# Start-up of the expert stage reordered: a priming gather on GpSimd, and earlier gate, weight-split and token-turn steps on ScalarE, VectorE and TensorE

A Trainium2 kernel in raw Bass, reviewed for correctness before it was run.

## The reference

~~~python
import jax, jax.numpy as jnp
from jax import lax
import numpy as np
D_MODEL = 1024
BATCH = 1
SEQ = 1024
DEPTH = 2
N_META = 16
CONV_CH = 512
CONV_K = 31
ATT_HEADS = 8
HEAD_DIM = 64
ATT_WIDTH = ATT_HEADS * HEAD_DIM
IDX_HEADS = 8
IDX_DIM = 64
TOPK_MAX = 256
Q_BLOCK = 128
ROPE_THETA = 10000.0
AB_SPLIT_WIDTHS = (CONV_CH, CONV_CH, ATT_WIDTH, ATT_WIDTH, ATT_WIDTH, IDX_HEADS * IDX_DIM, IDX_DIM, IDX_HEADS)
RNN_WIDTH = 1280
RNN_BLOCKS = 10
RNN_BLOCK_W = RNN_WIDTH // RNN_BLOCKS
RNN_CONV_K = 4
RG_C = 8.0
N_GROUPS = 4
EXPERTS_PER_GROUP = 8
N_EXPERTS = N_GROUPS * EXPERTS_PER_GROUP
TOP_K_INNER = 2
D_EXPERT = 512
EXPERT_BLOCK = 128
LN_EPS = 1e-5
DN_ALPHA = (2 * DEPTH) ** 0.25
DN_BETA = (8 * DEPTH) ** -0.25
N_EVEN = (DEPTH + 1) // 2
N_ODD = DEPTH // 2
kernel_name = 'hybrid_conv_dsa_rglru_hmoe'
def layer_norm(x, g, b):
    xf = x.astype(jnp.float32)
    mu = jnp.mean(xf, axis=-1, keepdims=True)
    var = jnp.mean(jnp.square(xf - mu), axis=-1, keepdims=True)
    y = (xf - mu) * lax.rsqrt(var + LN_EPS) * g.astype(jnp.float32) + b.astype(jnp.float32)
    return y.astype(x.dtype)
def causal_depthwise_conv(x, w, b):
    width, ch = w.shape
    y = lax.conv_general_dilated(x, w[:, None, :].astype(x.dtype), window_strides=(1,),
                                 padding=[(width - 1, 0)], dimension_numbers=('NWC', 'WIO', 'NWC'),
                                 feature_group_count=ch)
    return y + b.astype(x.dtype)
def rope(t, pos):
    d = t.shape[-1]
    half = d // 2
    inv_freq = ROPE_THETA ** (-2.0 * jnp.arange(half, dtype=jnp.float32) / d)
    ang = pos.astype(jnp.float32)[:, None] * inv_freq[None, :]
    cos = jnp.cos(ang)[None, :, None, :]
    sin = jnp.sin(ang)[None, :, None, :]
    t1 = t[..., :half].astype(jnp.float32)
    t2 = t[..., half:].astype(jnp.float32)
    return jnp.concatenate([t1 * cos - t2 * sin, t1 * sin + t2 * cos], axis=-1).astype(t.dtype)
def sparse_index_attention(q, k, v, qi, ki, wi, topk):
    bsz, length = q.shape[:2]
    n_blocks = -(-length // Q_BLOCK)
    padded = n_blocks * Q_BLOCK
    def pad(t):
        return jnp.pad(t, [(0, 0), (0, padded - length)] + [(0, 0)] * (t.ndim - 2))
    q, k, v, qi, ki, wi = (pad(t) for t in (q, k, v, qi, ki, wi))
    key_pos = jnp.arange(padded)
    ki32 = ki.astype(jnp.float32)
    take = jax.vmap(lambda t, i: t[i])
    def to_blocks(t):
        return jnp.moveaxis(t.reshape((bsz, n_blocks, Q_BLOCK) + t.shape[2:]), 1, 0)
    def block(args):
        qb, qib, wib, qpos = args
        logits = jnp.einsum('bqhd,bsd->bqhs', qib.astype(jnp.float32), ki32) * (IDX_DIM ** -0.5)
        score = jnp.einsum('bqhs,bqh->bqs', jax.nn.relu(logits), wib.astype(jnp.float32))
        score = jnp.where((key_pos[None, :] <= qpos[:, None])[None], score, -jnp.inf)
        _, idx = lax.top_k(score, topk)
        valid = idx <= qpos[None, :, None]
        k_sel = take(k, idx)
        v_sel = take(v, idx)
        s = jnp.einsum('bqhd,bqkhd->bqhk', qb.astype(jnp.float32), k_sel.astype(jnp.float32)) * (HEAD_DIM ** -0.5)
        p = jax.nn.softmax(jnp.where(valid[:, :, None, :], s, -jnp.inf), axis=-1)
        return jnp.einsum('bqhk,bqkhd->bqhd', p, v_sel.astype(jnp.float32)).astype(qb.dtype)
    out = lax.map(block, (to_blocks(q), to_blocks(qi), to_blocks(wi), key_pos.reshape(n_blocks, Q_BLOCK)))
    return jnp.moveaxis(out, 0, 1).reshape(bsz, padded, ATT_HEADS, HEAD_DIM)[:, :length]
def conv_sparse_attn_mixer(h, pos, n_keys, w_in, conv_w, conv_b, ln_g, ln_b, w_out):
    bsz, length, _ = h.shape
    offsets = np.cumsum(AB_SPLIT_WIDTHS)[:-1].tolist()
    a_val, a_gate, q, k, v, qi, ki, wi = jnp.split(h @ w_in, offsets, axis=-1)
    a = a_val * jax.nn.sigmoid(a_gate)
    a = jax.nn.silu(layer_norm(causal_depthwise_conv(a, conv_w, conv_b), ln_g, ln_b))
    q = rope(q.reshape(bsz, length, ATT_HEADS, HEAD_DIM), pos)
    k = rope(k.reshape(bsz, length, ATT_HEADS, HEAD_DIM), pos)
    v = v.reshape(bsz, length, ATT_HEADS, HEAD_DIM)
    qi = rope(qi.reshape(bsz, length, IDX_HEADS, IDX_DIM), pos)
    ki = rope(ki[:, :, None, :], pos)[:, :, 0]
    wi = wi * (IDX_HEADS ** -0.5)
    topk = min(TOPK_MAX, n_keys // 4)
    o = sparse_index_attention(q, k, v, qi, ki, wi, topk).reshape(bsz, length, ATT_WIDTH)
    return jnp.concatenate([a, o], axis=-1) @ w_out
def rg_lru(xr, w_a, b_a, w_x, b_x, lam):
    bsz, length, width = xr.shape
    xb = xr.reshape(bsz, length, RNN_BLOCKS, RNN_BLOCK_W)
    r = jax.nn.sigmoid(jnp.einsum('blnc,ncd->blnd', xb, w_a).reshape(bsz, length, width) + b_a).astype(jnp.float32)
    i = jax.nn.sigmoid(jnp.einsum('blnc,ncd->blnd', xb, w_x).reshape(bsz, length, width) + b_x).astype(jnp.float32)
    log_a = -RG_C * r * jax.nn.softplus(-lam.astype(jnp.float32))
    a = jnp.exp(log_a)
    u = jnp.sqrt(-jnp.expm1(2.0 * log_a)) * (i * xr.astype(jnp.float32))
    def combine(left, right):
        a1, b1 = left
        a2, b2 = right
        return a1 * a2, a2 * b1 + b2
    _, hs = lax.associative_scan(combine, (a, u), axis=1)
    return hs.astype(xr.dtype)
def rglru_mixer(h, w_in, conv_w, conv_b, w_a, b_a, w_x, b_x, lam, w_out):
    gate, xr = jnp.split(h @ w_in, 2, axis=-1)
    xr = causal_depthwise_conv(xr, conv_w, conv_b)
    y = rg_lru(xr, w_a, b_a, w_x, b_x, lam)
    return (jax.nn.gelu(gate) * y) @ w_out
def grouped_expert_ffn(xf, eid, w_gate, w_up, w_down):
    n_tok, d = xf.shape
    n_pairs = eid.shape[0]
    n_exp = w_gate.shape[0]
    order = jnp.argsort(eid)
    e_sorted = eid[order]
    counts = jnp.bincount(eid, length=n_exp)
    padded = (counts + EXPERT_BLOCK - 1) // EXPERT_BLOCK * EXPERT_BLOCK
    start = jnp.cumsum(counts) - counts
    pend = jnp.cumsum(padded)
    pstart = pend - padded
    dest = (pstart[e_sorted] + jnp.arange(n_pairs) - start[e_sorted]).astype(jnp.int32)
    n_blocks = -(-(n_pairs + n_exp * (EXPERT_BLOCK - 1)) // EXPERT_BLOCK)
    cap = n_blocks * EXPERT_BLOCK
    tok = jnp.full((cap,), n_tok, jnp.int32).at[dest].set((order // TOP_K_INNER).astype(jnp.int32))
    block_expert = jnp.minimum(jnp.searchsorted(pend, jnp.arange(n_blocks) * EXPERT_BLOCK, side='right'), n_exp - 1)
    x_pad = jnp.concatenate([xf, jnp.zeros((1, d), xf.dtype)], axis=0)
    xb = x_pad[tok].reshape(n_blocks, EXPERT_BLOCK, d)
    def run(args):
        xblk, e = args
        return (jax.nn.silu(xblk @ w_gate[e]) * (xblk @ w_up[e])) @ w_down[e]
    yb = lax.map(run, (xb, block_expert)).reshape(cap, d)
    slot_of_pair = jnp.zeros((n_pairs,), jnp.int32).at[order].set(dest)
    return yb[slot_of_pair]
def hierarchical_moe(h, wg, bg, we, be, w_gate, w_up, w_down):
    bsz, length, d = h.shape
    n_tok = bsz * length
    xf = h.reshape(n_tok, d)
    g_prob = jax.nn.softmax((xf @ wg + bg).astype(jnp.float32), axis=-1)
    g_p, g_idx = lax.top_k(g_prob, 1)
    e_logits = (xf @ we + be).astype(jnp.float32).reshape(n_tok, N_GROUPS, EXPERTS_PER_GROUP)
    e_logits = jnp.take_along_axis(e_logits, g_idx[:, :, None], axis=1)[:, 0]
    e_top, e_idx = lax.top_k(e_logits, TOP_K_INNER)
    gate = g_p * jax.nn.softmax(e_top, axis=-1)
    expert = (g_idx * EXPERTS_PER_GROUP + e_idx).reshape(-1)
    y_pairs = grouped_expert_ffn(xf, expert, w_gate, w_up, w_down).reshape(n_tok, TOP_K_INNER, d)
    y = jnp.einsum('nkd,nk->nd', y_pairs, gate.astype(y_pairs.dtype))
    return y.reshape(bsz, length, d)
def setup_inputs(seed: int = 0) -> dict:
    key = jax.random.key(seed)
    it = iter(jax.random.split(key, 32))
    def nrm(shape, scale):
        return jax.random.normal(next(it), shape, jnp.float32) * scale
    in_ab = int(sum(AB_SPLIT_WIDTHS))
    a0 = jax.random.uniform(next(it), (N_ODD, RNN_WIDTH), jnp.float32, minval=0.9, maxval=0.999)
    s = a0 ** (1.0 / RG_C)
    lam = jnp.log(s) - jnp.log1p(-s)
    return {
        'x': nrm((BATCH, SEQ, D_MODEL), 1.0),
        'meta_tokens': nrm((N_META, D_MODEL), 1.0),
        'ab_w_in': nrm((N_EVEN, D_MODEL, in_ab), D_MODEL ** -0.5),
        'ab_conv_w': nrm((N_EVEN, CONV_K, CONV_CH), CONV_K ** -0.5),
        'ab_conv_b': nrm((N_EVEN, CONV_CH), 0.02),
        'ab_ln_g': 1.0 + nrm((N_EVEN, CONV_CH), 0.02),
        'ab_ln_b': nrm((N_EVEN, CONV_CH), 0.02),
        'ab_w_out': nrm((N_EVEN, CONV_CH + ATT_WIDTH, D_MODEL), (CONV_CH + ATT_WIDTH) ** -0.5 * DN_BETA),
        'c_w_in': nrm((N_ODD, D_MODEL, 2 * RNN_WIDTH), D_MODEL ** -0.5),
        'c_conv_w': nrm((N_ODD, RNN_CONV_K, RNN_WIDTH), RNN_CONV_K ** -0.5),
        'c_conv_b': nrm((N_ODD, RNN_WIDTH), 0.02),
        'c_gate_a_w': nrm((N_ODD, RNN_BLOCKS, RNN_BLOCK_W, RNN_BLOCK_W), RNN_BLOCK_W ** -0.5),
        'c_gate_a_b': nrm((N_ODD, RNN_WIDTH), 0.02),
        'c_gate_x_w': nrm((N_ODD, RNN_BLOCKS, RNN_BLOCK_W, RNN_BLOCK_W), RNN_BLOCK_W ** -0.5),
        'c_gate_x_b': nrm((N_ODD, RNN_WIDTH), 0.02),
        'c_lambda': lam,
        'c_w_out': nrm((N_ODD, RNN_WIDTH, D_MODEL), RNN_WIDTH ** -0.5 * DN_BETA),
        'moe_router_group_w': nrm((DEPTH, D_MODEL, N_GROUPS), D_MODEL ** -0.5),
        'moe_router_group_b': nrm((DEPTH, N_GROUPS), 0.01),
        'moe_router_expert_w': nrm((DEPTH, D_MODEL, N_EXPERTS), D_MODEL ** -0.5),
        'moe_router_expert_b': nrm((DEPTH, N_EXPERTS), 0.01),
        'moe_w_gate': nrm((DEPTH, N_EXPERTS, D_MODEL, D_EXPERT), D_MODEL ** -0.5),
        'moe_w_up': nrm((DEPTH, N_EXPERTS, D_MODEL, D_EXPERT), D_MODEL ** -0.5),
        'moe_w_down': nrm((DEPTH, N_EXPERTS, D_EXPERT, D_MODEL), D_EXPERT ** -0.5 * DN_BETA),
        'ln_mix_g': 1.0 + nrm((DEPTH, D_MODEL), 0.02),
        'ln_mix_b': nrm((DEPTH, D_MODEL), 0.02),
        'ln_ffn_g': 1.0 + nrm((DEPTH, D_MODEL), 0.02),
        'ln_ffn_b': nrm((DEPTH, D_MODEL), 0.02),
    }
def reference(x, meta_tokens, ab_w_in, ab_conv_w, ab_conv_b, ab_ln_g, ab_ln_b, ab_w_out,
              c_w_in, c_conv_w, c_conv_b, c_gate_a_w, c_gate_a_b, c_gate_x_w, c_gate_x_b, c_lambda, c_w_out,
              moe_router_group_w, moe_router_group_b, moe_router_expert_w, moe_router_expert_b,
              moe_w_gate, moe_w_up, moe_w_down, ln_mix_g, ln_mix_b, ln_ffn_g, ln_ffn_b):
    bsz, seq, d = x.shape
    meta = jnp.broadcast_to(meta_tokens[None].astype(x.dtype), (bsz, N_META, d))
    h = jnp.concatenate([meta, x], axis=1)
    pos = jnp.arange(N_META + seq)
    for layer in range(DEPTH):
        j = layer // 2
        if layer % 2 == 0:
            m = conv_sparse_attn_mixer(h, pos, seq, ab_w_in[j], ab_conv_w[j], ab_conv_b[j],
                                       ab_ln_g[j], ab_ln_b[j], ab_w_out[j])
        else:
            m = rglru_mixer(h, c_w_in[j], c_conv_w[j], c_conv_b[j], c_gate_a_w[j], c_gate_a_b[j],
                            c_gate_x_w[j], c_gate_x_b[j], c_lambda[j], c_w_out[j])
        h = layer_norm(DN_ALPHA * h + m, ln_mix_g[layer], ln_mix_b[layer])
        f = hierarchical_moe(h, moe_router_group_w[layer], moe_router_group_b[layer],
                             moe_router_expert_w[layer], moe_router_expert_b[layer],
                             moe_w_gate[layer], moe_w_up[layer], moe_w_down[layer])
        h = layer_norm(DN_ALPHA * h + f, ln_ffn_g[layer], ln_ffn_b[layer])
    return h[:, N_META:]
_drawn_inputs = setup_inputs
def setup_inputs(seed=0):
    import zlib
    import numpy as np
    out = dict(_drawn_inputs(seed))
    spreads = {}
    factors = {'ab_conv_b': 4.657,
     'ab_ln_g': 6.657,
     'ab_ln_b': 7.095,
     'c_gate_a_b': 33.95,
     'c_gate_x_b': 8.0,
     'moe_router_group_b': 6.628,
     'moe_router_expert_b': 7.085}
    for name, (base, spread) in spreads.items():
        noise = np.random.default_rng([zlib.crc32(name.encode()), seed]).standard_normal(out[name].shape)
        drawn = base * np.exp(spread * noise) if base else spread * noise
        out[name] = __import__('jax').numpy.asarray(drawn.astype(out[name].dtype))
    for name, factor in factors.items():
        out[name] = (out[name] * factor).astype(out[name].dtype)
    return out
~~~

## The kernel before

This version passed the check below.

Parts that the change does not touch are left out, as marked.

~~~python
from contextlib import ExitStack
import numpy as np
import concourse.bass as bass
from concourse import mybir
ALU = mybir.AluOpType
ACT = mybir.ActivationFunctionType
F32 = mybir.dt.float32
F32R = mybir.dt.float32r
BF16 = mybir.dt.bfloat16
I32 = mybir.dt.int32
U32 = mybir.dt.uint32
X = mybir.AxisListType.X
P = 128
D = 1024
KC = D // P
META = 16
SEQ = 1024
T = META + SEQ
TP = 1044
TC = TP // 3
NB = 1 + SEQ // P
CONV_CH, CONV_K = 512, 31
CT = CONV_CH // P
HEADS, HD = 8, 64
TOPK = 256
RNN = 1280
RT = RNN // P
RCONV = 4
NG, EPG, NE = 4, 8, 32
FE = 512
MAXB = -(-(2 * T + NE * (P - 1)) // P)
ALPHA = float(4 ** 0.25)
EPS = 1e-5
NEG = -1.0e30
INDEX_PAIRS = 3
GLU_PAIRS = 4
EARLY_GATES = 2
PAIRS = INDEX_PAIRS + GLU_PAIRS + 4
ROT_PAIRS = PAIRS - GLU_PAIRS
ROT_QI, ROT_KI, ROT_Q, ROT_K = 0, 2, 3, 5
KEY_BITS = 32
RAW = 4
PAIR_TILES = 2 * (4 + GLU_PAIRS - EARLY_GATES)
PH = 4
NPH, TPH = T // PH, TP // PH
SHIFTS = -(-(CONV_K + PH - 1) // PH)
CG = CONV_CH * PH // P
GC = P // PH
C_ID, C_TRI, C_ONE, C_CAUSAL, C_I32 = 0, 128, 256, 384, 512
C_I128 = C_I32 + NE
C_IB = C_I128 + P
C_ROW = C_IB + MAXB
C_META = C_ROW + 1
C_PAIR = C_META + 1
C_PHASE = C_PAIR + 4 * NB
C_ALL = C_PHASE + P
UNUSED = 4096
# ... lines 58 to 74 left out
class Ctx:
# ... lines 76 to 80 left out
    def __exit__(self, *a):
        done = self.stack.__exit__(*a)
        if self.sems and a[0] is None:
            self.nc.clear_and_free_semaphores(self.sems)
            self.nc.all_engine_barrier()
        return done
    def sb(self, name, shape, dtype=F32, side=None):
        return self.stack.enter_context(self.nc.sbuf_tensor(name, shape, dtype, side=side))
    def ps(self, name, shape):
        return self.stack.enter_context(self.nc.psum_tensor(name, shape, F32))
    def sem(self, name):
        self.sems.append(self.nc.alloc_semaphore(name))
# ... lines 93 to 95 left out
STORE_INC = 4 * 16
RIGHT = "right"
# ... lines 98 to 206 left out
def rotary_pairs(nc, name, hT_hi, hT_lo, w_pairs_d, pair0, loops, cs, rot_d, rot0, glu=None, **kw):
# ... lines 208 to 213 left out
    def act_step(act, kind, stage, ps, s, p):
        fn = ACT.Sigmoid if kind and s == 0 else ACT.Copy
        return act.activation(stage[:, s, :].rearrange("p (j n) -> p j n", j=3), ps[:, :, 0:TC], fn)
    def step(eng, ch, kind, stage, t, p):
# ... lines 218 to 229 left out
WIDTH = [tok0(b) + toks(b) for b in range(NB)]
AT = [sum(WIDTH[:b]) for b in range(NB + 1)]
PICKED = [b for b in range(NB) if WIDTH[b] > TOPK]
NPICK = len(PICKED)
# ... lines 234 to 237 left out
LEAD_TILES = 2
UNITS_PER_ROUND, STEPS_PER_ROUND = 3, 2
def index_and_gates(nc, hT_d, hT_hi, hT_lo, w_d, cs, cos_d, sin_d, small, const, logits, rot_d, stage, score, qi, glu, weights, relu_out):
    ORDER_P = (2, 0, 1)
    TILES = [(p, s) for p in ORDER_P for s in range(2)] + [(PAIRS - EARLY_GATES + p, s) for p in range(EARLY_GATES) for s in range(2)]
    TILES += [(INDEX_PAIRS, s) for s in range(2)]
    NI, NT = 2 * INDEX_PAIRS, len(TILES)
    UNITS = NB * HEADS
    ROUNDS = UNITS // UNITS_PER_ROUND
    CUT = [min(w, 1024) for w in WIDTH]
    TAIL = WIDTH[-1] - 1024
    h_raw = score[:, 0:RAW * TP].rearrange("p (s n) -> p s n", s=RAW)
    u, ro = (score[:, a * TP:(a + 2) * TP].rearrange("p (s n) -> p s n", s=2) for a in (0, 2))
    with Ctx(nc) as c:
# ... lines 252 to 327 left out
        def _(act):
# ... lines 329 to 384 left out
            for r in range(ROUNDS):
                for n in range(r * UNITS_PER_ROUND, (r + 1) * UNITS_PER_ROUND):
                    relu(n)
                m = (r + 1) * STEPS_PER_ROUND - 1
                if m >= KC and m % KC == 1:
                    take_gate(LEAD_TILES + (m // KC - 1) // 3, (m // KC - 1) % 3)
                if m == 3 * KC + 1:
# ... lines 392 to 486 left out
        def _(pe):
# ... lines 488 to 534 left out
            LEAD = LEAD_TILES * 3 * KC
# ... lines 536 to 550 left out
ON_ACT = (5, 7, 8)
class Keys:
    STEPS = 4
    BEFORE = 2
# ... lines 555 to 598 left out
VB = 7
VALUES_AFTER = {3: (0, 1), 4: (2, 3), 5: (4, 5, 6), 6: (7, 8)}
OUTER = 4
def project_v(nc, const, hT_hi, hT_lo, raw, loaded, v, score, keys, glu, glu_d, load_first):
    W = HEADS * HD
# ... lines 604 to 737 left out
ORDER = (0, 8, 1, 7, 2, 6, 3, 5, 4)
STEPS = [(h, b) for h in range(HEADS) for b in ORDER]
N = len(STEPS)
PAIR_END = 2 * NB
GROUP = 4
def key_groups(b):
    return [range(j, min(j + GROUP, b + 1)) for j in range(0, b + 1, GROUP)]
def group_order():
    at, norm_at, k = [], [], 0
    for n in range(N + 1):
        if n < N:
            at.append(k)
            k += len(key_groups(STEPS[n][1]))
        if n and n % PAIR_END == 0:
            norm_at.append(k)
            k += len(key_groups(NB - 1))
    return at, norm_at
BANDS, BAND_RING = SHIFTS * 3, 2
FIRST_TAPS, TAPS_A, TAPS_B = 2 * BANDS, 5, 4
TAPS = CG * BANDS
CONV_STEPS = -(-(TAPS - FIRST_TAPS) // (TAPS_A + TAPS_B))
W4 = CG // CT
BESIDE_PART = {0: 0, 1: 1, 3: 2}
MEAN_AT, CENTRE_AT, VAR_AT, ROOT_AT, SCALE_AT, SWISH_AT, OUT_AT = (CONV_STEPS + n for n in (1, 4, 6, 11, 13, 15, 17))
# ... lines 762 to 771 left out
def attention_and_conv(nc, first, band_loaded, loaded, const, v, score, oT, glu4, cb, lnp, a_d, aT):
    at, norm_at = group_order()
    turned_before = [sum(len(key_groups(b)) for _, b in STEPS[:n]) for n in range(N + 1)]
    PAD = SHIFTS - 1
    with Ctx(nc) as d:
        b_raw, raw, read_head, read_band = first
        qs, k_hi, k_lo = (d.sb(n, [P, 2, TP], F32R) for n in ("q_hi_lo", "k_hi", "k_lo"))
        sm, pr = d.sb("sm", [P, 2, T]), d.sb("pr", [P, 2, T])
# ... lines 780 to 869 left out
        def _(pe):
# ... lines 871 to 892 left out
            def variances(t):
# ... lines 894 to 896 left out
                for i in range(W4):
                    last = pe.matmul(c_ps[:, 0:NPH], phase, spare[:, t % 2, i, :], start=t == 0 and i == 0, stop=t == CT - 1 and i == W4 - 1)
                last.then_inc(var_mm, 1)
            def scores(n):
# ... lines 901 to 962 left out
        def _(act):
# ... lines 964 to 1009 left out
            def p_high(n):
# ... lines 1011 to 1013 left out
                for k, js in enumerate(key_groups(STEPS[n][1]), at[n]):
                    act.wait_ge(t_mm, k + 1)
                    rows = META if len(js) == 1 and js[0] == 0 else P
                    src = t_ps[k % 2][0:rows, 0:len(js) * P].rearrange("p (j q) -> p j q", q=P)[:, :, 0:q]
                    act.activation(pT[0:rows, n % 2, js[0]:js[-1] + 1, 0, 0:q], src, ACT.Copy).then_inc(p_hi_done, 1)
# ... lines 1019 to 1045 left out
        def _(dve):
# ... lines 1047 to 1057 left out
            def p_low(n):
# ... lines 1059 to 1061 left out
                for g, (k, js) in enumerate(enumerate(key_groups(STEPS[n][1]), at[n])):
                    dve.wait_ge(p_hi_done, turned_before[n] + g + 1)
                    rows = META if len(js) == 1 and js[0] == 0 else P
                    src = t_ps[k % 2][0:rows, 0:len(js) * P].rearrange("p (j q) -> p j q", q=P)[:, :, 0:q]
                    two = pT[0:rows, n % 2, js[0]:js[-1] + 1, :, 0:q]
# ... lines 1067 to 1133 left out
LN_STEPS = 5
# ... lines 1135 to 1147 left out
def mix_out(nc, name, const, srcs, w_d, resid_d, gb_d, wr_d, rb_d, h_d, sum_d, logits, first, scratch=None):
    K = sum(n for _, n, _ in srcs)
# ... lines 1150 to 1161 left out
    with Ctx(nc) as c:
# ... lines 1163 to 1176 left out
        block = c.block()
        blocks, row0 = list(range(first, NB)), tok0(first)
        @block.sync
        def _(sp):
# ... lines 1181 to 1301 left out
EXPERT_CHUNK, EXPERT_CHUNKS = 2048, 6
SUM_CHUNKS, GAIN_CHUNK = (2, 3, 4, 5, 0), 1
class Sums:
    def __init__(self, c, name, raw, sum_d, gb_d, first, out0):
        self.raw, self.sum_d, self.gb_d, self.out0 = raw, sum_d, gb_d, out0
        self.blocks = list(range(first, NB))
        self.gains_loaded = c.sem(name + "gbl")
        self.loaded = [c.sem(name + f"xl{n}") for n in range(len(self.blocks))]
# ... lines 1310 to 1320 left out
def experts(nc, name, const, logits, h_d, sum_d, wg_d, wu_d, wd_d, first, raw, sums):
    CH, NCH = EXPERT_CHUNK, EXPERT_CHUNKS
    nb = NB - first
    B = slice(first, NB)
    n_tok = T if first == 0 else SEQ
    with Ctx(nc) as c:
        w_hi, w_lo = c.sb(name + "whi", [P, NCH, CH], F32R), c.sb(name + "wlo", [P, NCH, CH], F32R)
        ix, sx = c.sb(name + "ix", [P, 1], I32), c.sb(name + "sx", [P, 1], I32)
        x = c.sb(name + "x", [P, D])
        x_hi, x_lo = c.sb(name + "xh", [P, KC, P], F32R), c.sb(name + "xl", [P, KC, P], F32R)
# ... lines 1331 to 1337 left out
        oh = [t3("_o1", NE), t3("_o2", NE)]
        m1, m2, gs, tmp, first_i = (c.sb(name + n, [P, NB, 1]) for n in ("_m1", "_m2", "_gs", "_tm", "_id"))
        step_b, cum = c.sb(name + "_sb", [P, NE * nb]), c.sb(name + "_cu", [P, NE * nb])
        nblk, pend, pst, one32, below = (c.sb(name + n, [P, NE]) for n in ("_nb", "_pe", "_ps", "_o3", "_be"))
        cnt_i = c.sb(name + "_ci", [P, NE], I32)
        slot, at_p, at_b = (c.sb(name + n, [P, NB, 2]) for n in ("_sl", "_ap", "_ab"))
        slot_i = c.sb(name + "_si", [P, NB, 2], I32)
        is_p, is_b = c.sb(name + "_isp", [P, 2, NB, P]), c.sb(name + "_isb", [P, 2, NB, MAXB])
        gates, is_g, by_slot = t3("_gates", 2), c.sb(name + "_isg", [P, 2, NB, MAXB]), c.sb(name + "_bys", [P, MAXB])
        pair_i, tok_i = c.sb(name + "_pair", [P, MAXB], I32), c.sb(name + "_tok", [P, MAXB], I32)
        of_blk, row = c.sb(name + "_ofb", [P, 1]), c.sb(name + "_row", [1, 2 * MAXB + 1])
        meta_i = c.sb(name + "_meta", [1, 2 * MAXB + 1], I32)
        N_AT, E_AT, R_AT = 0, 1, 1 + MAXB
        g_ps, u_ps = c.ps(name + "g", [P, 512]), c.ps(name + "u", [P, 512])
        y_ps, xt_ps, ht_ps = c.ps(name + "yp", [P, 2, 512]), c.ps(name + "xt", [P, 2, 512]), c.ps(name + "ht", [P, 512])
        landed = [c.sem(name + f"_landed{i}") for i in range(NCH)]
        hi_done = [c.sem(name + f"_hi{i}") for i in range(NCH)]
        lo_done = [c.sem(name + f"_lo{i}") for i in range(NCH)]
        chain, act_sem, routed, rank_mm, hot_p, hot_b, slots_mm, blk_done, blk_mm, listed, indexed, hot_g, by_slot_mm, by_slot_done = (
            c.sem(name + n) for n in ("_c", "_a", "_r", "_m", "_hp", "_hb", "_sm", "_bd", "_bm", "_ls", "_in", "_hg", "_bym", "_byd"))
        x_zero, ix_done, sx_done, ix_taken, sx_taken, x_in, x_tr, x_hi_done, x_lo_done, g_mm, u_mm, sg_done, hid_done, h_tr, h_hi_done, h_lo_done = (
            c.sem(name + n) for n in ("_xz", "_ix", "_sx", "_ixt", "_sxt", "_x_in", "_x_tr", "_x_hi", "_x_lo", "_g_mm", "_u_mm", "_sg", "_hid",
                                      "_h_tr", "_h_hi", "_h_lo"))
        y_mm, y_taken, y_stored, y_free = (c.sem(name + n) for n in ("_y_mm", "_y_taken", "_y_stored", "_y_free"))
        used = [c.sem(name + "_us0"), g_mm, c.sem(name + "_us2"), u_mm, c.sem(name + "_us4"), y_mm]
        WG, WU, WD = (0, 1), (2, 3), (4, 5)
        block = c.block()
        def bc(t, w):
            return t[:, B, :].broadcast_to([P, nb, w])
        def blocks_but_two(eng):
            eng.wait_ge(listed, 1)
            return eng.snap(eng.value_load(meta_i[0:1, N_AT:N_AT + 1], min_val=NE - 2, max_val=MAXB - 2))
        @block.sync
        def _(sp):
            def load(i, e, new=None, into=None):
                into = i if into is None else into
                r = 4 if i < 4 else 2
                w, at = (wg_d, wu_d, wd_d)[i // 2], (i % 2) * r
                src = w[bass.ds(e, 1), :, :].rearrange("a (p c) n -> (a p) c n", p=P)[:, at:at + r, :]
                dst = raw[:, into, :].rearrange("p (c n) -> p c n", c=r)
                if new is None:
# ... lines 1379 to 1389 left out
            m = blocks_but_two(sp)
            reload(WG + WU + WD, 1)
            reload(WG + WU, 2)
            with sp.Fori(2, m + 1) as g:
                reload(WG + WU, g + 1)
                reload(WD, g)
            e = sp.value_load(meta_i[0:1, bass.ds(m + 1 + E_AT, 1)], min_val=0, max_val=NE - 1)
            for i in WD:
                sp.wait_ge(lo_done[i - 4], m + 2)
                load(i, e, into=i - 4)
            sp.wait_ge(lo_done[1], m + 3)
            sums.load_gains(sp)
            sp.wait_ge(y_stored, m * 16 + 32)
            sums.load_rows(sp)
        @block.gpsimd
        def _(pool):
            def gather(at):
                return pool.indirect_dma_start(x[:], None, h_d, bass.IndirectOffsetOnAxis(at.bitcast(U32), 0),
                                               bounds_check=n_tok - 1, oob_is_err=False)
            def scatter(g):
                at = pool.snap(g)
                pool.wait_ge(y_taken, g + 1)
                pool.tensor_copy(sx[:], tok_i[:, bass.ds(at, 1)]).then_inc(sx_done, 1)
                pool.wait_ge(sx_done, g + 1)
                pool.sem_inc(sx_taken, 1)
                pool.indirect_dma_start(sum_d, bass.IndirectOffsetOnAxis(sx[:, 0:1].bitcast(U32), 0), y[:], None,
                                        bounds_check=n_tok - 1, oob_is_err=False, compute_op=ALU.add).then_inc(y_stored, 16)
                pool.wait_ge(y_stored, g * 16 + 16)
                pool.sem_inc(y_free, 1)
            pool.memset(x[:], 0.0).then_inc(x_zero, 1)
            pool.sem_inc(y_free, 1)
            pool.wait_ge(x_zero, 1)
            pool.wait_ge(indexed, 1)
            gather(tok_i[:, 0:1]).then_inc(x_in, 16)
            pool.wait_ge(x_tr, 1)
            gather(tok_i[:, 1:2]).then_inc(x_in, 16)
            pool.wait_ge(x_tr, 2)
            gather(tok_i[:, 2:3]).then_inc(x_in, 16)
            m = blocks_but_two(pool)
            before_m = pool.snap(m - 1)
            with pool.Fori(0, before_m) as g:
                pool.wait_ge(x_tr, g + 3)
                pool.tensor_copy(ix[:], tok_i[:, bass.ds(g + 3, 1)]).then_inc(ix_done, 1)
                pool.wait_ge(ix_done, g + 1)
                pool.sem_inc(ix_taken, 1)
                gather(ix[:, 0:1]).then_inc(x_in, 16)
                scatter(g)
            scatter(before_m)
            last = pool.snap(m + 1)
            pool.wait_ge(x_tr, m + 2)
            pool.tensor_copy(ix[:], tok_i[:, bass.ds(last, 1)]).then_inc(ix_done, 1)
            scatter(m)
            pool.wait_ge(ix_done, m)
            pool.sem_inc(ix_taken, 1)
            pool.wait_ge(y_taken, m + 2)
            pool.sem_inc(sx_taken, 1)
            pool.indirect_dma_start(sum_d, bass.IndirectOffsetOnAxis(ix[:, 0:1].bitcast(U32), 0), x[:], None,
                                    bounds_check=n_tok - 1, oob_is_err=False, compute_op=ALU.add).then_inc(y_stored, 16)
            pool.wait_ge(y_stored, m * 16 + 32)
            pool.sem_inc(y_free, 1)
        @block.scalar
        def _(act):
            def split_w(i, g, fresh=False):
                act.wait_ge(landed[i], g * 16 + 16)
                if not fresh:
                    act.wait_ge(used[i], g)
                act.activation(w_hi[:, i, :], raw[:, i, :], ACT.Copy).then_inc(hi_done[i], 1)
            def split_x(g):
                act.wait_ge(x_tr, g + 1)
                act.activation(x_hi[:].rearrange("p k n -> p (k n)"), xt_ps[:].rearrange("p a n -> p (a n)"), ACT.Copy
# ... lines 1460 to 1466 left out
            def take_y(g):
                act.wait_ge(y_mm, g + 1)
                act.wait_ge(y_free, g + 1)
                act.activation(y[:], y_ps[:].rearrange("p a n -> p (a n)"), ACT.Copy, scale=by_slot[:, bass.ds(g, 1)]).then_inc(y_taken, 1)
            def split_last_w(i, m):
                act.wait_ge(landed[i], m * 16 + 48)
                act.wait_ge(used[i], m + 2)
                act.activation(w_hi[:, i, :], raw[:, i, :], ACT.Copy).then_inc(hi_done[i], 1)
            def turn(g):
                split_h(g)
                for i in WG:
                    split_w(i, g + 2)
                silu(g + 1)
                for i in WU:
                    split_w(i, g + 2)
                split_x(g + 2)
                split_w(4, g + 1)
                take_y(g)
                split_w(5, g + 1)
            def last_turn(m):
                split_h(m)
                split_last_w(0, m)
                silu(m + 1)
                split_last_w(1, m)
                act.wait_ge(h_tr, m + 2)
                act.activation(x_hi[:, 0:FE // P, :].rearrange("p k n -> p (k n)"), ht_ps[:], ACT.Copy).then_inc(h_hi_done, 1)
                take_y(m)
                act.wait_ge(y_mm, m + 2)
                for j, ps in enumerate((g_ps, u_ps)):
                    ins = act.activation(x[:, 512 * j:512 * j + 512], ps[:], ACT.Copy, scale=by_slot[:, bass.ds(m + 1, 1)])
                ins.then_inc(y_taken, 1)
            act.wait_ge(routed, 1)
            act.activation(g_c[:, B, :], g_e[:, B, :], ACT.Exp).then_inc(act_sem, 1)
            act.wait_ge(routed, 3)
            act.activation(tmp[:, B, :], tmp[:, B, :], ACT.Exp).then_inc(act_sem, 1)
            for i in range(NCH):
                split_w(i, 0, True)
            split_x(0)
            for i in WG:
                split_w(i, 1)
            silu(0)
            for i in WU:
                split_w(i, 1)
            split_x(1)
            m = blocks_but_two(act)
            with act.Fori(0, m) as g:
                turn(g)
            last_turn(m)
        @block.vector
        def _(dve):
            ch = Chain(dve, chain)
            link = ch.link
            def iota(n):
                return const[:, C_I32:C_I32 + n].rearrange("p (a n) -> p a n", a=1).broadcast_to([P, nb, n])
            def onehot(vals, w, m, out):
                link(dve.tensor_reduce(m[:, B, :], vals, X, ALU.max))
                link(dve.tensor_tensor(out[:, B, :], vals, bc(m, w), ALU.is_lt))
                link(dve.scalar_tensor_tensor(out[:, B, :], out[:, B, :], 64.0, iota(w), ALU.mult, ALU.add))
                link(dve.tensor_reduce(first_i[:, B, :], out[:, B, :], X, ALU.min))
                link(dve.tensor_tensor(out[:, B, :], iota(w), bc(first_i, w), ALU.is_equal))
            def grid(at, n, j):
                return (const[:, at:at + n].rearrange("p (a n) -> p a n", a=1).broadcast_to([P, nb, n]),
                        lambda t: t[:, B, j:j + 1].broadcast_to([P, nb, n]))
            def route():
                link(dve.memset(one32[:], 1.0))
# ... lines 1532 to 1545 left out
                link(dve.tensor_tensor(both[:, B, :], oh[0][:, B, :], oh[1][:, B, :], ALU.add))
                if first == 0:
                    link(dve.tensor_scalar(both[:, 0, :], both[:, 0, :], const[:, C_META:C_META + 1], None, ALU.mult))
                dve.sem_inc(routed, 1)
# ... lines 1550 to 1556 left out
                link(dve.tensor_scalar(nblk[:], cnt_i[:], 1.0, None, ALU.max))
                link(dve.tensor_tensor_scan(pend[:], one32[:], nblk[:], 0.0, ALU.mult, ALU.add))
                link(dve.tensor_tensor(pst[:], pend[:], nblk[:], ALU.subtract))
                link(dve.scalar_tensor_tensor(cum[:], pst[:].rearrange("p (e b) -> p e b", b=1).broadcast_to([P, NE, nb]),
                                              float(P), by_e, ALU.mult, ALU.add))
                link(dve.tensor_tensor(cum[:], cum[:], xt_ps[:, 1, 0:NE * nb], ALU.subtract))
                link(dve.tensor_tensor(rank[:, B, :], xt_ps[:, 0, 0:NE * nb].rearrange("p (e b) -> p b e", b=nb),
                                       by_e.rearrange("p e b -> p b e"), ALU.add))
                for j in range(2):
                    link(dve.tensor_tensor(e1[:, B, :], rank[:, B, :], oh[j][:, B, :], ALU.mult))
                    link(dve.tensor_reduce(slot[:, B, j:j + 1], e1[:, B, :], X, ALU.add))
                link(dve.tensor_copy(slot_i[:, B, :], slot[:, B, :]))
                link(dve.tensor_scalar(slot_i[:, B, :], slot_i[:, B, :], P - 1, None, ALU.bitwise_and))
                link(dve.tensor_copy(at_p[:, B, :], slot_i[:, B, :]))
                link(dve.tensor_tensor(at_b[:, B, :], slot[:, B, :], at_p[:, B, :], ALU.subtract))
                pairs = const[:, C_PAIR + 2 * first * NB:C_PAIR + 2 * (first + 1) * NB].rearrange("p (b j) -> p b j", j=2)
                for j in range(2):
                    ib, of = grid(C_IB, MAXB, j)
                    link(dve.tensor_tensor(is_b[:, j, B, :], ib, of(at_b), ALU.is_equal))
                    dve.tensor_tensor(is_b[:, j, B, :], is_b[:, j, B, :], of(pairs), ALU.mult).then_inc(hot_b, 1)
                for j in range(2):
                    ip, of = grid(C_I128, P, j)
                    dve.tensor_tensor(is_p[:, j, B, :], ip, of(at_p), ALU.is_equal).then_inc(hot_p, 1)
                link(dve.tensor_scalar(below[:], pend[:], const[:, C_ROW:C_ROW + 1], None, ALU.is_le))
                dve.tensor_reduce(of_blk[:], below[:], X, ALU.add).then_inc(blk_done, 1)
                dve.wait_ge(slots_mm, 2)
                link(dve.tensor_scalar(pair_i[:], ht_ps[:, 0:MAXB], float(UNUSED), None, ALU.add))
                dve.tensor_scalar(tok_i[:], pair_i[:], 1, None, ALU.logical_shift_right).then_inc(indexed, 1)
                dve.wait_ge(blk_mm, 1)
                link(dve.tensor_scalar(row[0:1, E_AT:E_AT + MAXB], u_ps[0:1, 0:MAXB], float(NE - 1), None, ALU.min))
                link(dve.tensor_scalar(row[0:1, N_AT:N_AT + 1], pend[0:1, NE - 1:NE], -2.0, None, ALU.add))
                link(dve.memset(row[0:1, R_AT:R_AT + 1], 1.0))
                link(dve.tensor_tensor(row[0:1, R_AT + 1:R_AT + MAXB], row[0:1, E_AT + 1:E_AT + MAXB],
                                       row[0:1, E_AT:E_AT + MAXB - 1], ALU.not_equal))
                dve.tensor_copy(meta_i[:], row[:]).then_inc(listed, 1)
            def gate_values():
                dve.wait_ge(act_sem, 2)
                link(dve.tensor_reduce(gs[:, B, :], g_c[:, B, :], X, ALU.add))
                link(dve.reciprocal(gs[:, B, :], gs[:, B, :]))
                link(dve.tensor_scalar(m1[:, B, :], tmp[:, B, :], 1.0, None, ALU.add))
                link(dve.reciprocal(m1[:, B, :], m1[:, B, :]))
                link(dve.scalar_tensor_tensor(gates[:, B, 0:1], m1[:, B, :], 1.0 / ALPHA, gs[:, B, :], ALU.mult, ALU.mult))
                link(dve.tensor_tensor(gates[:, B, 1:2], gates[:, B, 0:1], tmp[:, B, :], ALU.mult))
                if first == 0:
                    link(dve.tensor_scalar(gates[:, 0, :], gates[:, 0, :], const[:, C_META:C_META + 1], None, ALU.mult))
                for j in range(2):
                    ib, of = grid(C_IB, MAXB, j)
                    link(dve.tensor_tensor(is_g[:, j, B, :], ib, of(at_b), ALU.is_equal))
                    dve.tensor_tensor(is_g[:, j, B, :], is_g[:, j, B, :], of(gates), ALU.mult).then_inc(hot_g, 1)
            def slot_gates():
                dve.wait_ge(by_slot_mm, 1)
                dve.tensor_copy(by_slot[:], y_ps[:, 0, 0:MAXB]).then_inc(by_slot_done, 1)
            def split_w(i, g):
                dve.wait_ge(hi_done[i], g + 1)
                if not (isinstance(g, int) and g == 0):
                    dve.wait_ge(used[i], g)
                dve.tensor_tensor(w_lo[:, i, :], raw[:, i, :], w_hi[:, i, :].bitcast(F32), ALU.subtract
                                  ).then_inc(lo_done[i], 1)
            def split_x(g):
                dve.wait_ge(x_hi_done, g + 1)
                dve.tensor_tensor(x_lo[:].rearrange("p k n -> p (k n)"), xt_ps[:].rearrange("p a n -> p (a n)"),
                                  x_hi[:].rearrange("p k n -> p (k n)").bitcast(F32), ALU.subtract).then_inc(x_lo_done, 1)
            def hidden(g):
                dve.wait_ge(sg_done, g + 1)
                dve.wait_ge(u_mm, g + 1)
                if not (isinstance(g, int) and g == 0):
                    dve.wait_ge(h_tr, g)
                dve.tensor_tensor(hid[:].rearrange("p (c r) -> p c r", r=P), sg[:].rearrange("p (r c) -> p c r", r=P),
# ... lines 1625 to 1633 left out
                                  ).then_inc(lo_done[i], 1)
            def turn(g):
                split_h(g)
                for i in WG:
                    split_w(i, g + 2)
                split_w(2, g + 2)
                hidden(g + 1)
                split_w(3, g + 2)
                split_x(g + 2)
                for i in WD:
                    split_w(i, g + 1)
            def last_turn(m):
                split_h(m)
                split_last_w(0, m)
                split_last_w(1, m)
                hidden(m + 1)
                dve.wait_ge(h_hi_done, m + 2)
                dve.tensor_tensor(x_lo[:, 0:FE // P, :].rearrange("p k n -> p (k n)"), ht_ps[:],
                                  x_hi[:, 0:FE // P, :].rearrange("p k n -> p (k n)").bitcast(F32), ALU.subtract).then_inc(h_lo_done, 1)
            route()
            for i in WG:
                split_w(i, 0)
            split_x(0)
            for i in WU + WD:
                split_w(i, 0)
            gate_values()
            for i in WG:
                split_w(i, 1)
            split_w(2, 1)
            hidden(0)
            slot_gates()
            split_w(3, 1)
            split_x(1)
            m = blocks_but_two(dve)
            with dve.Fori(0, m) as g:
                turn(g)
            last_turn(m)
        @block.tensor
        def _(pe):
            def transpose_x(g):
                pe.wait_ge(x_in, g * 16 + 16)
                if not (isinstance(g, int) and g == 0):
                    pe.wait_ge(x_lo_done, g)
                for k in range(KC):
                    last = pe.transpose(xt_ps[:, k // 4, (k % 4) * P:(k % 4) * P + P], x[:, k:D:KC],
                                        const[:, C_ID:C_ID + P])
                last.then_inc(x_tr, 1)
            def transpose_h(g):
                pe.wait_ge(hid_done, g + 1)
                if not (isinstance(g, int) and g == 0):
                    pe.wait_ge(h_lo_done, g)
                for k in range(4):
                    last = pe.transpose(ht_ps[:, k * P:(k + 1) * P], hid[:, k * P:(k + 1) * P], const[:, C_ID:C_ID + P])
# ... lines 1687 to 1695 left out
            def down(g, beside=None):
                pe.wait_ge(h_lo_done, g + 1)
                if not (isinstance(g, int) and g == 0):
                    pe.wait_ge(y_taken, g)
                for i in WD:
                    pe.wait_ge(lo_done[i], g + 1)
                    for k in (2 * i - 8, 2 * i - 7):
                        for j in range(2):
                            a = slice((k % 2) * D + j * 512, (k % 2) * D + j * 512 + 512)
                            last = mm3(pe, y_ps[:, j, :], (h_hi[:, k, :], h_lo[:, k, :]), (w_hi[:, i, a], w_lo[:, i, a]),
                                       k == 0, k == 3)
                    last.then_inc(used[i], 1)
                    if i == WD[0] and beside is not None:
                        beside()
            def last_down(m):
# ... lines 1711 to 1724 left out
                up(1, g + 1)
                up(2, g + 1)
                up(3, g + 1)
            def turn(g):
                up_turn(g)
                transpose_x(g + 2)
                down(g)
            pe.wait_ge(routed, 2)
            src = both[:, B, :].rearrange("p b e -> p e b")
            pe.matmul(xt_ps[:, 0, 0:NE * nb], const[:, C_TRI:C_TRI + P], src, start=True, stop=True)
            pe.matmul(xt_ps[:, 1, 0:NE * nb], const[:, C_ONE:C_ONE + P], src, start=True, stop=True).then_inc(rank_mm, 1)
            for j in range(2):
                pe.wait_ge(hot_b, j + 1)
                pe.wait_ge(hot_p, j + 1)
                for b in range(first, NB):
                    last = pe.matmul(ht_ps[:, 0:MAXB], is_p[:, j, b, :], is_b[:, j, b, :], start=j == 0 and b == first,
                                     stop=j == 1 and b == NB - 1)
                last.then_inc(slots_mm, 1)
            pe.wait_ge(blk_done, 1)
            pe.matmul(u_ps[0:1, 0:MAXB], of_blk[:], const[:, C_ID:C_ID + MAXB], start=True, stop=True).then_inc(blk_mm, 1)
            transpose_x(0)
            pe.wait_ge(x_lo_done, 1)
            up(0, 0)
            up(1, 0)
            pe.wait_ge(listed, 1)
            up(2, 0)
            up(3, 0)
            transpose_x(1)
            for j in range(2):
                pe.wait_ge(hot_g, j + 1)
                for b in range(first, NB):
                    last = pe.matmul(y_ps[:, 0, 0:MAXB], is_p[:, j, b, :], is_g[:, j, b, :], start=j == 0 and b == first,
                                     stop=j == 1 and b == NB - 1)
            last.then_inc(by_slot_mm, 1)
            pe.wait_ge(by_slot_done, 1)
            m = blocks_but_two(pe)
            with pe.Fori(0, m) as g:
                turn(g)
            up_turn(m)
            down(m, beside=lambda: transpose_h(pe.snap(m + 1)))
            last_down(m)
TURN_SETS = 3
def combine(nc, name, const, sums, out_d, hT_hi, hT_lo, beside=None):
    blocks, x = sums.blocks, sums.rows
    N = len(blocks)
    turned = hT_hi is not None
    with Ctx(nc) as c:
        stat = c.sb(name + "st", [P, N, 18])
        g_ps = c.ps(name + "g", [P, 2, 512])
        t_ps = [c.ps(name + f"t{s}", [P, 2, 512]) for s in range(TURN_SETS)]
        stored = c.sem(name + "so")
        chain, padded, gain_in, var_done, root_done, scales, centred, gained, normed, t_mm, hi_d, lo_d = (
            c.sem(name + n) for n in ("ch", "pad", "gin", "vd", "rtd", "scl", "cen", "gain", "nd", "tm", "hd", "ld"))
        block = c.block()
# ... lines 1779 to 1794 left out
        def _(dve):
# ... lines 1796 to 1817 left out
            for n in range(N + 4):
# ... lines 1819 to 1824 left out
                if 2 <= n <= N + 1:
                    gain(n - 2)
                if turned and n >= 4:
                    low(n - 4)
            if turned:
# ... lines 1830 to 1832 left out
        def _(act):
# ... lines 1834 to 1844 left out
            for n in range(N + 3):
                if n < N:
                    root(n)
                if 1 <= n <= N:
                    centre(n - 1)
                if turned and n >= 3:
                    high(n - 3)
        @block.gpsimd
# ... lines 1853 to 1870 left out
ODD_TILES = [(0, 1)] + [tile for t in range(RT) for tile in ((t + 1, 1), (t, 0)) if tile[0] < RT]
GATE_UNITS = [(j, a0, min(TC, T - a0)) for j in range(2) for a0 in range(0, T, TC)]
def gated_recurrence(nc, hT_hi, hT_lo, w_pairs_d, raw, w_loaded, wab, wab_loaded, rp, gate):
    B_A, B_X, LAM, CB, CW = 0, RT, 2 * RT, 3 * RT, 4 * RT
    NT, NU = len(ODD_TILES), len(GATE_UNITS)
    with Ctx(nc) as c:
# ... lines 1877 to 1884 left out
        conv_d, gate_mm, sig_d, act_d, e_d, sq_d, ix_d, h_d, y_d = (
            c.sem("rg_" + n) for n in ("cd", "mm", "sg", "ad", "ed", "sq", "ix", "h", "y"))
        block = c.block()
        @block.sync
# ... lines 1889 to 2049 left out
def trunk(nc, A, out):
    dram = lambda n, s, d=F32: nc.dram_tensor(n, s, d).ap()
# ... lines 2052 to 2055 left out
    with Ctx(nc) as g:
# ... lines 2057 to 2061 left out
        with Ctx(nc) as c:
# ... lines 2063 to 2066 left out
            with Ctx(nc) as x:
                pre = x.sb("pre", [P, BAND_RING * SHIFTS * P + 2 * TP], side=RIGHT)
                wv_raw = pre[:, 0:KC * HEADS * HD].rearrange("p (k n) -> p k n", k=KC)
                first = first_loads(pre, rot_d, A["conv_band"], band_loaded, qk_loaded)
                def load_first(sp):
                    _, _, load_head, load_band = first
                    load_band(sp, 0)
                    load_head(sp, 0)
# ... lines 2075 to 2103 left out
                oT = c.sb("oT", [P, 4, T])
                attention_and_conv(nc, first, band_loaded, qk_loaded, const, v, score, oT, glu4, cb, lnp, a_d, aT)
            mix_out(nc, "m0", const, [(aT, CT, True), (oT, 4, False)], A["w_out0"],
                    A["h0"], A["ln_mix0"], A["wr0"], A["rb0"], h1_d, s1_d, logits, 0, score[:, 0:3 * D])
# ... lines 2108 to 2130 left out
def lay_out(i):
# ... lines 2132 to 2143 left out
    ki_wi = [np.tile(ki[:, 32 * half:32 * half + 32], (1, 4)) for half in range(2)]
# ... lines 2145 to 2162 left out
    const[:, C_I128:C_I128 + P] = np.arange(P)
    const[:, C_IB:C_IB + MAXB] = P * np.arange(MAXB)
    const[:, C_ROW] = r
    const[:, C_META] = r < META
    for first in range(2):
        for b in range(first, NB):
            for j in range(2):
                pair = 2 * (tok0(b) - tok0(first) + r) + j - UNUSED
                const[:, C_PAIR + 2 * (first * NB + b) + j] = np.where(r < toks(b), pair, 0)
    const[:, C_PHASE:C_PHASE + P] = r[:, None] // GC == r[None, :] // GC
    by_group = lambda m: np.tile(m.reshape(CG, GC).T, (PH, 1))
# ... lines 2174 to 2180 left out
    A = {
        "hT": hT.reshape(KC, P, TP), "h0": h0, "w_even": w_even, "cos": np.tile(np.cos(ang), (4, 1)), "sin": np.tile(np.sin(ang), (4, 1)),
# ... lines 2183 to 2197 left out
def kernel(**inputs):
# ... lines 2199 to 2202 left out
    aps = {k: nc.dram_tensor("in_" + k, v.shape, mybir.dt.from_np(v.dtype), kind="ExternalInput").ap() for k, v in arrays.items()}
    out = nc.dram_tensor("out", (SEQ, D), F32, kind="ExternalOutput").ap()
# ... lines 2205 to 2208 left out
~~~

## The change

The change shortens the time before the expert loop reaches its steady state. GpSimd runs one dummy gather early, with all indices zero, so that the first real gather does not pay a first-use cost. VectorE fills its wait for the slot matmuls with the first two weight splits, and the gate values and their matmul move ahead of the first token transpose. The second block's transpose and split move ahead of the last up-projection chunk, so that block 1 is ready sooner on all three engines.

~~~diff
--- before.py
+++ after.py
@@ -1354,8 +1354,9 @@
         hi_done = [c.sem(name + f"_hi{i}") for i in range(NCH)]
         lo_done = [c.sem(name + f"_lo{i}") for i in range(NCH)]
         chain, act_sem, routed, rank_mm, hot_p, hot_b, slots_mm, blk_done, blk_mm, listed, indexed, hot_g, by_slot_mm, by_slot_done = (
             c.sem(name + n) for n in ("_c", "_a", "_r", "_m", "_hp", "_hb", "_sm", "_bd", "_bm", "_ls", "_in", "_hg", "_bym", "_byd"))
+        primed = c.sem(name + "_primed")
         x_zero, ix_done, sx_done, ix_taken, sx_taken, x_in, x_tr, x_hi_done, x_lo_done, g_mm, u_mm, sg_done, hid_done, h_tr, h_hi_done, h_lo_done = (
             c.sem(name + n) for n in ("_xz", "_ix", "_sx", "_ixt", "_sxt", "_x_in", "_x_tr", "_x_hi", "_x_lo", "_g_mm", "_u_mm", "_sg", "_hid",
                                       "_h_tr", "_h_hi", "_h_lo"))
         y_mm, y_taken, y_stored, y_free = (c.sem(name + n) for n in ("_y_mm", "_y_taken", "_y_stored", "_y_free"))
@@ -1415,11 +1416,15 @@
                 pool.indirect_dma_start(sum_d, bass.IndirectOffsetOnAxis(sx[:, 0:1].bitcast(U32), 0), y[:], None,
                                         bounds_check=n_tok - 1, oob_is_err=False, compute_op=ALU.add).then_inc(y_stored, 16)
                 pool.wait_ge(y_stored, g * 16 + 16)
                 pool.sem_inc(y_free, 1)
+            pool.memset(ix[:], 0).then_inc(x_zero, 1)
+            pool.wait_ge(x_zero, 1)
+            gather(ix[:, 0:1]).then_inc(primed, 16)
+            pool.wait_ge(primed, 16)
             pool.memset(x[:], 0.0).then_inc(x_zero, 1)
             pool.sem_inc(y_free, 1)
-            pool.wait_ge(x_zero, 1)
+            pool.wait_ge(x_zero, 2)
             pool.wait_ge(indexed, 1)
             gather(tok_i[:, 0:1]).then_inc(x_in, 16)
             pool.wait_ge(x_tr, 1)
             gather(tok_i[:, 1:2]).then_inc(x_in, 16)
@@ -1501,14 +1506,14 @@
             act.activation(tmp[:, B, :], tmp[:, B, :], ACT.Exp).then_inc(act_sem, 1)
             for i in range(NCH):
                 split_w(i, 0, True)
             split_x(0)
-            for i in WG:
-                split_w(i, 1)
+            split_w(0, 1)
             silu(0)
-            for i in WU:
-                split_w(i, 1)
+            split_w(1, 1)
+            split_w(2, 1)
             split_x(1)
+            split_w(3, 1)
             m = blocks_but_two(act)
             with act.Fori(0, m) as g:
                 turn(g)
             last_turn(m)
@@ -1573,13 +1578,14 @@
                 for j in range(2):
                     ib, of = grid(C_IB, MAXB, j)
                     link(dve.tensor_tensor(is_b[:, j, B, :], ib, of(at_b), ALU.is_equal))
                     dve.tensor_tensor(is_b[:, j, B, :], is_b[:, j, B, :], of(pairs), ALU.mult).then_inc(hot_b, 1)
-                for j in range(2):
                     ip, of = grid(C_I128, P, j)
                     dve.tensor_tensor(is_p[:, j, B, :], ip, of(at_p), ALU.is_equal).then_inc(hot_p, 1)
                 link(dve.tensor_scalar(below[:], pend[:], const[:, C_ROW:C_ROW + 1], None, ALU.is_le))
                 dve.tensor_reduce(of_blk[:], below[:], X, ALU.add).then_inc(blk_done, 1)
+                split_w(0, 0)
+                split_w(1, 0)
                 dve.wait_ge(slots_mm, 2)
                 link(dve.tensor_scalar(pair_i[:], ht_ps[:, 0:MAXB], float(UNUSED), None, ALU.add))
                 dve.tensor_scalar(tok_i[:], pair_i[:], 1, None, ALU.logical_shift_right).then_inc(indexed, 1)
                 dve.wait_ge(blk_mm, 1)
@@ -1650,21 +1656,21 @@
                 dve.wait_ge(h_hi_done, m + 2)
                 dve.tensor_tensor(x_lo[:, 0:FE // P, :].rearrange("p k n -> p (k n)"), ht_ps[:],
                                   x_hi[:, 0:FE // P, :].rearrange("p k n -> p (k n)").bitcast(F32), ALU.subtract).then_inc(h_lo_done, 1)
             route()
-            for i in WG:
+            gate_values()
+            for i in WU:
+                split_w(i, 0)
+            slot_gates()
+            for i in WD:
                 split_w(i, 0)
             split_x(0)
-            for i in WU + WD:
-                split_w(i, 0)
-            gate_values()
             for i in WG:
                 split_w(i, 1)
             split_w(2, 1)
+            split_x(1)
             hidden(0)
-            slot_gates()
             split_w(3, 1)
-            split_x(1)
             m = blocks_but_two(dve)
             with dve.Fori(0, m) as g:
                 turn(g)
             last_turn(m)
@@ -1741,22 +1747,22 @@
                                      stop=j == 1 and b == NB - 1)
                 last.then_inc(slots_mm, 1)
             pe.wait_ge(blk_done, 1)
             pe.matmul(u_ps[0:1, 0:MAXB], of_blk[:], const[:, C_ID:C_ID + MAXB], start=True, stop=True).then_inc(blk_mm, 1)
+            for j in range(2):
+                pe.wait_ge(hot_g, j + 1)
+                for b in range(first, NB):
+                    last = pe.matmul(y_ps[:, 0, 0:MAXB], is_p[:, j, b, :], is_g[:, j, b, :], start=j == 0 and b == first,
+                                     stop=j == 1 and b == NB - 1)
+            last.then_inc(by_slot_mm, 1)
             transpose_x(0)
             pe.wait_ge(x_lo_done, 1)
             up(0, 0)
             up(1, 0)
             pe.wait_ge(listed, 1)
             up(2, 0)
+            transpose_x(1)
             up(3, 0)
-            transpose_x(1)
-            for j in range(2):
-                pe.wait_ge(hot_g, j + 1)
-                for b in range(first, NB):
-                    last = pe.matmul(y_ps[:, 0, 0:MAXB], is_p[:, j, b, :], is_g[:, j, b, :], start=j == 0 and b == first,
-                                     stop=j == 1 and b == NB - 1)
-            last.then_inc(by_slot_mm, 1)
             pe.wait_ge(by_slot_done, 1)
             m = blocks_but_two(pe)
             with pe.Fori(0, m) as g:
                 turn(g)
~~~

## The check

The check is the build for the chip, then a run in the instruction-level simulator with its race detector on. The run must end, and the outputs must be finite and agree with the reference within bounds. The ways it can end:

A. it passes
B. a data race: two accesses to the same memory (SBUF, PSUM or DRAM) that nothing orders, a PSUM bank conflict among them
C. a semaphore race: a wait that different increments can meet, or an increment or clear that is not ordered with a wait and can change what the wait sees
D. deadlock or hang: instructions wait on each other for ever, whether the build finds the cycle, the simulator stops, or the run times out
E. NaN or inf turns up in an output or on the way
F. wrong values: finite, but they differ from the reference by more than the check allows
G. a read of memory that was never written or still holds another tile's data, or an access out of bounds
H. the build refuses the kernel: no space, an operand or instruction that the hardware rules do not allow, or a check of the builder such as low-precision accumulation
I. the chip stops the program with an error

## The review, before the run

**Priming gather (GpSimd).** `memset(ix)` raises `x_zero` to 1 and the gather waits for it. `primed` reaches 16 before `memset(x)`, which raises `x_zero` to 2, and `wait_ge(x_zero, 2)` precedes the first real gather. The later `tensor_copy(ix...)` follows the completed primer. Index 0 is in bounds, and `h_d` belongs to the preceding stage. Safe.

**`route()` with splits inside.** `split_w(0, 0)` and `split_w(1, 0)` wait for `hi_done`, which ScalarE raises after `routed >= 3`. The old code also needed `routed` at 3 before anything after `route()`. No visible line from `nblk` onward raises it, so it comes before the new splits. `split_w` is a closure defined before `route()` is called. Safe.

**Merged one-hot loop.** `of` is rebound only after its last use with `at_b` and `pairs`. `hot_b` and `hot_p` still reach 2. Safe.

**Gate matmul moved ahead.** TensorE waits for `hot_g` before `transpose_x(0)`. VectorE reaches `gate_values()` after `blk_mm`, which TensorE has already issued, so there is no cycle. `slot_gates()` reads `y_ps`, and `down(0)` still follows `pe.wait_ge(by_slot_done, 1)`. The transposes and up-projections use other PSUM tensors. Safe.

**`xt_ps` and `u_ps`.** `transpose_x(0)` needs `x_in`, hence `indexed`, which follows VectorE's reads of the rank results. `up(2, 0)` still follows `listed`. `transpose_x(1)` waits for `x_lo_done >= 1`, so both readers of `xt_ps` are finished. Safe.

**Progress.** `x_in` reaches 32 from `x_tr` 1. `split_w(2, 1)` needs `up(2, 0)` and the reload. `split_x(1)` needs `x_tr` 2. `split_w(3, 1)` needs `u_mm` 1, and `hidden(0)` needs `u_mm` 1 and `sg_done` 1. Every wait has an earlier producer, so no deadlock is found.

**`x_hi` and `x_lo`, the place that deserves the least trust.** Each is a single buffer, `[P, KC, P]`. TensorE reads them in every `up(i, g)`. ScalarE overwrites all of `x_hi` in `split_x(g)`, whose only wait is `act.wait_ge(x_tr, g + 1)`. VectorE overwrites all of `x_lo` after `x_hi_done`.

In the old prologue two things protected block 0's operands. `transpose_x(1)` followed `up(3, 0)` on TensorE, and the Trainium skill (PSUM — Partial Sum Buffer) says matmuls complete in program order, so `x_tr` at 2 implied that `up(3, 0)` had finished. ScalarE also ran `split_w(3, 1)`, which waits for `used[3]`, that is `u_mm >= 1`, before `split_x(1)`.

The change removes both. TensorE now runs `up(2, 0)`, `transpose_x(1)`, `up(3, 0)`. ScalarE now runs `split_w(2, 1)`, `split_x(1)`, `split_w(3, 1)`.

When `x_tr` becomes 2, `up(3, 0)` has still to read the second half of block 0's `x_hi` and `x_lo`. The strongest facts ScalarE holds are `g_mm >= 1`, `used[2] >= 1` and `x_tr >= 2`, and none covers `up(3, 0)`. It may therefore write block 1's tokens into `x_hi` during those matmuls.

VectorE has the same hole: `split_x(1)` now precedes `hidden(0)`, where it first waits for `u_mm`. `lo_done[3]` orders only the weights. The `landed[2]` wait may delay ScalarE, but it orders nothing against `up(3, 0)`.

The body of `up` is left out, but the up-projection must read the tokens. A wait inside it could not hold back the ScalarE write, because `split_x`'s waits are visible. The loop body is intact: `turn` places `transpose_x(g + 2)` after `up(3, g + 1)`, and ScalarE's `split_w(3, g + 2)` precedes `split_x(g + 2)`.

**Numerics.** No arithmetic changed. Without a detector, the harm would be block 0's up-projection mixing in tokens of block 1.

A 6%, B 87%, C 2%, D 2%, E 0%, F 2%, G 0%, H 1%, I 0%.

Forecast: B

## The result

The version failed with a data race.

~~~text
RaceCondition: Single-core race (core 0)
WRITE(e0xh) without proper synchronization with prior op READ(e0xh) which is PE instruction #4178, but this WRITE is only synchronized with PE instructions through #4176.
Prior Instruction I-9223 :  PE Matmult out=[dt.float32@e0u_set:[[512, 128], [1, 512]]] in=[dt.float32r@e0wlo_set+6144:[[12288, 128], [1, 512]], dt.float32r@e0xh_set+512:[[1024, 128], [1, 128]]] start_tensor_calc=False stop_tensor_calc=False tile_size=(128, 128) tile_position=(0, 0) 
Current Instruction I-8771 : ACT Activation wait:S[e0_x_tr]>=2 out=[dt.float32r@e0xh_set:[[1024, 128], [1, 1024]]] in=[dt.float32@e0xt_set:[[1024, 128], [1, 1024]], 0, 1, 0] func=ActivationFunctionType.Copy  update:S[e0_x_hi]++1
~~~

## The repair

A later version passed the same check. Against the failing version:

~~~diff
--- before.py
+++ after.py
@@ -1505,18 +1505,19 @@
             act.wait_ge(routed, 3)
             act.activation(tmp[:, B, :], tmp[:, B, :], ACT.Exp).then_inc(act_sem, 1)
             for i in range(NCH):
                 split_w(i, 0, True)
             split_x(0)
             split_w(0, 1)
             silu(0)
             split_w(1, 1)
             split_w(2, 1)
+            act.wait_ge(u_mm, 1)
             split_x(1)
             split_w(3, 1)
             m = blocks_but_two(act)
             with act.Fori(0, m) as g:
                 turn(g)
             last_turn(m)
         @block.vector
         def _(dve):
             ch = Chain(dve, chain)
~~~

## Why

The fault is on `x_hi`, which exists once: `x_hi, x_lo = c.sb(name + "xh", [P, KC, P], F32R), ...`. TensorE reads it for block 0 during the up-projections. ScalarE overwrites all of it for block 1 in `split_x(1)`, whose own wait is `act.wait_ge(x_tr, g + 1)`, that is `x_tr` at 2.

Before the change, two separate orders protected the read:
- **TensorE:** it ran `up(3, 0)` and then `transpose_x(1)`, whose last transpose raises `x_tr`. So `x_tr` at 2 came after every read of block 0.
- **ScalarE:** it ran `split_w(3, 1)` before `split_x(1)`. That call contains `act.wait_ge(used[i], g)`, and the list `used = [..., c.sem(name + "_us2"), u_mm, ...]` makes `used[3]` the semaphore `u_mm`.

Either order would have been enough. The change removed both: TensorE now has `transpose_x(1)` before `up(3, 0)`, and ScalarE has `split_x(1)` before `split_w(3, 1)`.

The tool's message fits this line by line.
- The write is an ACT Activation with `wait:S[e0_x_tr]>=2` and `func=ActivationFunctionType.Copy`. It covers `e0xh` over 128 partitions and 1024 columns, the whole tile. That is `split_x(1)`.
- The read is a PE matmul into `e0u` that takes `e0wlo_set+6144` and `e0xh_set+512`. Chunks are 2048 columns wide, so 6144 is the start of chunk 3. Slices of `x_hi` are 128 wide, so 512 is slice 4, the first of the second half. That is the start of the work on chunk 3, and for block 0 it is `up(3, 0)`.
- The write is ordered with PE only "through #4176", and the read is #4178. ScalarE knows of PE only as far as the `x_tr` increment, and the matmuls of `up(3, 0)` come just after it.

`x_lo` had the same hole. VectorE's `split_x(1)` waits only for `x_hi_done` and now stands before `hidden(0)`, where `dve.wait_ge(u_mm, g + 1)` comes. The run stopped at `e0xh`, so no report on `x_lo` is shown.

The repair is one line: `act.wait_ge(u_mm, 1)` before `split_x(1)` on ScalarE. `u_mm` marks the up-projection of a block as complete, since `hidden(0)` waits for the same value before it uses that result. ScalarE therefore cannot overwrite `x_hi` until `up(3, 0)` has finished.

It covers `x_lo` as well. VectorE waits for the second increment of `x_hi_done`, and ScalarE gives that only after the new wait. No cycle arises, because `up(3, 0)` needs nothing from block 1's split.

This is a cure, not a silencing of the check. It restores the missing read-before-overwrite edge. The order on TensorE stays as changed, so the second transpose is still issued early; the new wait holds back the split into `x_hi` and `x_lo`, and with it what stands behind that split on ScalarE and VectorE, `hidden(0)` among them. The later version passed the same check.

The priming gather, the merged one-hot loop, the early gate matmul and the weight splits inside `route()` are untouched by the repair and played no part in this report.

Three things are not settled. The body of `up` is left out, so the exact line that raises `u_mm` is inferred from `used` and from `hidden`. Whether the values would have come out wrong in this run is not shown. The time saved or lost by the new wait is not shown.

## On a chip

The fault is a real hazard on a chip: the Trainium skill (Trainium Architecture — The Big Picture) says that engines run in parallel and synchronise only through semaphores, and none orders ScalarE's write after TensorE's read. If ScalarE arrives early, part of block 0's up-projection is computed with block 1's tokens, giving wrong numbers. Whether that happens depends on timing, since ScalarE may be held long enough by the `landed` wait of `split_w(2, 1)`; no chip run is shown.

## The review in hindsight

The review was right in letter and in place. The deciding step was to ask what `x_tr` at 2 proves about TensorE once `transpose_x(1)` stands before `up(3, 0)`, and then to list everything else ScalarE holds: "The strongest facts ScalarE holds are `g_mm >= 1`, `used[2] >= 1` and `x_tr >= 2`, and none covers `up(3, 0)`."

It also read `used[3]` as `u_mm`. That showed the old `split_w(3, 1)` to be a hidden guard of `x_hi` as well as of the weight chunk. It then followed the hole to `x_lo` and checked that the loop body keeps both guards.

One point could have been sharper. It said that the change removes both protections, but not that either reordering alone would have stayed ordered. That is the useful fact for a repair: restoring one edge is enough, and the repair does exactly that. No claim of safety in the review is contradicted by the run.

## What to carry to other kernels

When a producer's step is moved earlier on its engine, ask again what its semaphore proves: an increment that used to come after the last read of a buffer may now come before it. A wait inside a helper for one buffer can also be the only guard of another buffer that is written later on the same engine, so list the facts the engine still holds at each overwrite after any reordering. When two engines are reordered in one change, check the pair together, because each move can be safe alone and unsafe with the other.
